# A change to a kernel

A Trainium2 kernel in raw Bass. Each change is traced through the code before it is run; then its result is given, and at the end why.

## The inputs

From the reference program:

~~~python
D_MODEL = 1024
BATCH = 1
SEQ = 512
DEPTH = 2
CHUNK = 64
Q_BLOCK = 128
EPS = 1e-6
D_PLE = 256
D_FF = 2816
A_HEADS = 8
A_KV_HEADS = 2
A_HEAD_DIM = 64
A_WINDOW = 128
A_WINDOW_CHUNKS = A_WINDOW // CHUNK
S5_CH = 256
S5_GROUP = 16
S5_GROUPS = S5_CH // S5_GROUP
S5_STATE = 64
C_HEADS = 8
C_HEAD_DIM = 64
C_Q_RANK = 256
C_KV_RANK = 128
IDX_HEADS = 4
IDX_DIM = 64
TOPK_MAX = 256
D_HEADS = 4
D_HEAD_DIM = 64
EV_WIDTHS = (A_HEADS * A_HEAD_DIM, A_KV_HEADS * A_HEAD_DIM, A_KV_HEADS * A_HEAD_DIM, S5_CH)
EV_IN = A_HEADS * A_HEAD_DIM + 2 * A_KV_HEADS * A_HEAD_DIM + S5_CH
EV_OUT = A_HEADS * A_HEAD_DIM + S5_CH
OD_WIDTHS = (C_Q_RANK, C_KV_RANK, IDX_DIM, IDX_HEADS,
             2 * D_HEADS * D_HEAD_DIM, 2 * D_HEADS * D_HEAD_DIM, 2 * D_HEADS * D_HEAD_DIM)
OD_IN = C_Q_RANK + C_KV_RANK + IDX_DIM + IDX_HEADS + 6 * D_HEADS * D_HEAD_DIM
OD_OUT = C_HEADS * C_HEAD_DIM + 2 * D_HEADS * D_HEAD_DIM
kernel_name = 'hybrid_streaming_encoder'
~~~

The reference program's inputs, by name, type and shape:

~~~text
x: float32 [1, 512, 1024]
p: float32 [2, 1, 512, 256]
norms: float32 [2, 4, 1024]
ffn_w_gate: float32 [2, 2, 1024, 2816]
ffn_w_up: float32 [2, 2, 1024, 2816]
ffn_w_down: float32 [2, 2, 2816, 1024]
ple_w_gate: float32 [2, 1024, 1024]
ple_w_proj: float32 [2, 256, 1024]
ev_w_in: float32 [1, 1024, 1024]
ev_w_out: float32 [1, 768, 1024]
a_sinks: float32 [1, 8]
s5_lam_re: float32 [1, 16, 64]
s5_lam_im: float32 [1, 16, 64]
s5_log_dt: float32 [1, 16]
s5_b_re: float32 [1, 16, 64, 16]
s5_b_im: float32 [1, 16, 64, 16]
s5_c_re: float32 [1, 16, 16, 64]
s5_c_im: float32 [1, 16, 16, 64]
s5_d: float32 [1, 16, 16]
s5_w_glu: float32 [1, 256, 256]
od_w_in: float32 [1, 1024, 1988]
od_w_out: float32 [1, 1024, 1024]
c_q_norm: float32 [1, 256]
c_kv_norm: float32 [1, 128]
c_w_uq: float32 [1, 256, 512]
c_w_uk: float32 [1, 128, 8, 64]
c_w_uv: float32 [1, 128, 8, 64]
c_w_qidx: float32 [1, 256, 256]
d_lam_q1: float32 [1, 64]
d_lam_k1: float32 [1, 64]
d_lam_q2: float32 [1, 64]
d_lam_k2: float32 [1, 64]
d_head_norm: float32 [1, 128]
final_norm: float32 [1024]
~~~

## The kernel

This version passes the check below. Parts that the changes do not touch are left out, as marked.

~~~python
from contextlib import ExitStack
import math
import concourse.bass as bass
from concourse import mybir
F32 = mybir.dt.float32
F32R = mybir.dt.float32r
I32 = mybir.dt.int32
ACT = mybir.ActivationFunctionType
ALU = mybir.AluOpType
AX_X = mybir.AxisListType.X
MULT, ADD, SUB = ALU.mult, ALU.add, ALU.subtract
P = 128
D = 1024
T = 512
FF = 2816
KD = D // P
NF = FF // P
# ... lines 18 to 25 left out
HD = 64
# ... lines 27 to 40 left out
PLAINS = (6, 4, 6, 4)
PLAIN_BANKS = ((0, 1), (2, 3), (5, 6), (0, 1), (2, 3), (0, 1))
SQUARED = (2, 6)
FAST_BEFORE = tuple(sum(NF - p for p in PLAINS[:f]) for f in range(4))
# ... lines 45 to 56 left out
CHOOSING = tuple(m for m in range(NQ) if (m + 1) * QB > KEEP)
# ... lines 58 to 60 left out
D_UNITS = 4 * NQ
# ... lines 62 to 70 left out
SELECTS = {4: 1, 6: 1, 7: 5, 8: 5, 9: 4, 10: 4, 11: 4, 12: 3, 13: 4, 14: 1}
# ... lines 72 to 95 left out
def encoder(nc, A, out):
    with ExitStack() as ctx:
# ... lines 98 to 105 left out
        at_x_lo = at_x + 4 * KD * T
        act_hi, at_hi = sb("act_hi", [P, NF * T], F32R)
# ... lines 108 to 128 left out
        def over(name, shape, where, dt=F32):
            return nc.alloc_sbuf_tensor_at(name, shape, dt, offset=where)
        free_hi, free_lo = at_hi + 8 * tile_bytes, at_lo + 8 * tile_bytes
# ... lines 132 to 136 left out
        prob = [over(f"prob{i}", [P, HEADS, P], a)
                for i, a in enumerate((free_lo + 24576, at_hi + 8192))]
# ... lines 139 to 143 left out
        sc_re = over("sc_re", [P, S5_J, S5_C], at_hi + 6 * tile_bytes)
        sc_im = over("sc_im", [P, S5_J, S5_C], at_hi + 7 * tile_bytes)
# ... lines 146 to 155 left out
        c_re = over("c_re", [P, S5_J, S5_P, S5_L], at_hi)
        c_im = over("c_im", [P, S5_J, S5_P, S5_L], at_hi + 4096)
        w_re = over("w_re", [P, S5_J, P], at_hi + 8192)
# ... lines 159 to 168 left out
        b_re, b_im, bb_re, bb_im, c0_re, c0_im, c_neg = (
            over(name, [P, S5_J, S5_P], at_x_lo + 4 * tile_bytes + 512 * i) for i, name in enumerate(
# ... lines 171 to 196 left out
                for m, a in zip(CHOOSING, (free_lo + 18432, free_lo + 16384, free_lo + 14336))]
        lam_vec = over("lam_vec", [P, 4, HD], free_lo + 19456)
        work = over("work", [P, T], free_lo + 20480)
        rank = over("rank", [P, T], free_lo + 22528)
        pt = over("pt", [P, 2, T], free_lo + 24576)
        relu = over("relu", [P, IDX, T], at_lo)
        lam_prod = over("lam_prod", [P, 2, HD], at_lo + 4 * tile_bytes)
        o_d = over("o_d", [P, 4, T], at_hi + 4 * tile_bytes)
        unused = over("unused", [P, 4, T], at_lo + 4 * tile_bytes)
        q_t = over("q_t", [P, 4, T], at_x)
        k_t = over("k_t", [P, 4, T], at_x + 8192)
        v_h = over("v_h", [P, 4, T], at_x_lo)
        sm = [over(f"sm{i}", [P, T], a) for i, a in enumerate(
            (at_t1, at_t1 + 2048, at_t2, at_t2 + 2048, at_square, at_square + 2048))]
# ... lines 211 to 217 stand in the diff
        xs_hi = over("xs_hi", [P, 4, KH, HALF], at_hi + 6 * tile_bytes, F32R)
        xs_lo = over("xs_lo", [P, 4, KH, HALF], at_hi + 14 * tile_bytes, F32R)
        corner_hi = over("corner_hi", [P, KH, HALF], at_hi + 2 * tile_bytes, F32R)
        corner_lo = over("corner_lo", [P, KH, HALF], at_hi + 4 * tile_bytes, F32R)
        part_sum = over("part_sum", [P, 4, T], at_x)
        p_raw = over("p_raw", [P, PLE_K, T], at_hi)
        p_hi = over("p_hi", [P, PLE_K, T], at_hi + 2 * tile_bytes, F32R)
        p_lo = over("p_lo", [P, PLE_K, T], at_hi + 4 * tile_bytes, F32R)
        result = over("result", [P, KD, T], free_lo)
        first_sq = over("first_sq", [P, KD, T], free_lo)
        ps = ctx.enter_context(nc.psum_tensor("ps", [P, 8, T], F32))
        scratch_u = nc.dram_tensor("scratch_u", [S5_G * S5_P, S5_L, S5_C], F32).ap()
        scratch_y = nc.dram_tensor("scratch_y", [S5_G * S5_P, S5_L, S5_C], F32).ap()
        raw_loaded = [sem(f"raw_loaded{i}") for i in range(SLOTS)]
        hi_ready = sem("hi_ready")
        split_ready = sem("split_ready")
        chunk_used = sem("chunk_used")
# ... lines 235 to 245 left out
        squared = sem("squared")
        rstd_ready = sem("rstd_ready")
        tile_done = sem("tile_done")
        z_ready = sem("z_ready")
        p_loaded = sem("p_loaded")
        p_hi_ready = sem("p_hi_ready")
        p_ready = sem("p_ready")
        ple_scaled = sem("ple_scaled")
        ple_gate = sem("ple_gate")
        ple_term = sem("ple_term")
        x_free = sem("x_free")
        stored = sem("stored")
        out_ready = sem("out_ready")
        end = {n: sem(f"end_{n}") for n in ("square", "sums", "std", "rstd", "diag", "spread",
                                            "copied", "gained", "out")}
        ffn_sems = {n: sem(f"ffn_{n}") for n in (
            "gate_scaled", "silu_done", "up_scaled", "prod_done", "act_hi_ready", "act_ready")}
        fast = {n: sem(f"fast_{n}") for n in (
            "blocks_loaded", "blocks_added",
            "x_gained", "x_normed", "x_sums", "x_hi", "x_ready", "w_sums", "t_hi",
            "t_ready", "product", "copied", "folded", "half_copied", "right_scaled")}
        tab = sem("tab")
        tab_act = sem("tab_act")
        tab_pe = sem("tab_pe")
        tab_taps = sem("tab_taps")
        tab_zero = sem("tab_zero")
        tab_c = sem("tab_c")
        tab_moved = sem("tab_moved")
        tab_in = sem("tab_in")
        glu_loaded = sem("glu_loaded")
        pads_ready = sem("pads_ready")
        u_moved = sem("u_moved")
        u_sorted = sem("u_sorted")
        y_moved = sem("y_moved")
        s5 = {n: sem(f"s5_{n}") for n in ("x_done", "step", "state_ready", "y_done", "y_copied",
                                          "skip_done", "gelu_done", "glu_done", "gate_ready",
                                          "prod_done", "hi_ready", "lo_ready")}
# ... lines 283 to 295 left out
        def turn_of(first, j, i=0):
            return i + (first + j) // SLOTS
        def split_hi(act, first, j, i=0):
# ... lines 299 to 302 left out
            if not isinstance(i, int) or first + 4 * i + j >= SLOTS:
                act.wait_ge(chunk_used, i * 4 + (first + j - SLOTS + 1))
            act.activation(w_hi[:, slot], raw[:, slot], ACT.Copy).then_inc(hi_ready, 1)
        def split_lo(dve, first, j, i=0):
# ... lines 307 to 311 left out
               .then_inc(split_ready, 1)
        def counted(each, f, i, b, n):
            return i * (2 * each) + (each * (b - PLAINS[f] + FAST_BEFORE[f]) + n)
        def sums_counted(f, i, b, n):
            done = 3 * FAST_BEFORE[f] - 2 * f
            if isinstance(i, int) and 2 * i + b < PLAINS[f] + 2:
                return done + 2 * (2 * i + b - PLAINS[f]) + n
            return i * 6 + (done + 3 * (b - PLAINS[f]) - 2 + n)
        def halves_of(first, b):
            turn = 2 * (first % SLOTS)
            t2 = (turn + 4) % (2 * SLOTS)
            t4 = t2 + 1 + b % 2
            return {"own": slice(turn, turn + 2), "B11": turn, "B21": turn + 1,
                    "T13": slice((turn + 2), (turn + 4)), "T1": turn + 2, "T3": turn + 3,
                    "T24": slice(t2, t4 + 1, t4 - t2), "T2": t2, "T4": t4,
                    "B22": (turn + 7) % (2 * SLOTS)}
        def banks_of(b):
            return ((5, 6, 7), (0, 1, 2))[b % 2]
        def loaded_sums(b):
            return other_sums[:] if b % 2 else w_sum[:, 0:2]
        def quarter(a, o):
            rows = slice(0, KH) if o == 4 else slice(KH, KD)
            return a[:, rows, slice(HALF, T) if o == 6 else slice(0, HALF)]
        def z_base(n):
            return 0 if n == 1 else EV_IN
        def tiles_before(n, k):
            return KD * (n - 1) + k + 1
        AFTER = 8
        POOL_OUT = 2
        def sums_before(n):
            return sum(KD - 1 if m == 0 else 2 * KD - 1 - GROUP * (m in SQUARED) for m in range(n))
        def squares_before(n):
            return KD + GROUP * SQUARED.index(n)
        def gained_lo(dve, n, k):
            dve.wait_ge(x_hi_ready, KD * n + k + 1)
# ... lines 347 to 351 left out
        def reciprocal_root(dve, n):
            dve.wait_ge(std_ready, n + 1)
            dve.reciprocal(rstd[:], std[:]).then_inc(rstd_ready, 1)
            dve.wait_ge(rstd_ready, n + 1)
# ... lines 356 to 362 left out
        def ffn_up_dve(dve, f, n, first):
            s = ffn_sems
            plain = PLAINS[f]
            pair = plain // 2
            def gate(t):
                dve.wait_ge(chunk_used, first + 2 * t + 1)
                dve.tensor_tensor(t1[:, t % 2], ps[:, PLAIN_BANKS[t][0]], rstd[:], MULT)\
                   .then_inc(s["gate_scaled"], 1)
            def up(t):
                dve.wait_ge(chunk_used, first + 2 * t + 2)
                dve.tensor_tensor(t2[:, t % 2], ps[:, PLAIN_BANKS[t][1]], rstd[:], MULT)\
                   .then_inc(s["up_scaled"], 1)
            def plain_product(t):
                dve.wait_ge(s["up_scaled"], t + 1 + NF * f)
                dve.wait_ge(s["silu_done"], t + 1 + NF * f)
                dve.tensor_tensor(act_f[:, t * T:(t + 1) * T], t2[:, t % 2], t1[:, t % 2], MULT)\
                   .then_inc(s["prod_done"], 1)
            def normalised(pair):
                rows = slice(2 * pair, 2 * pair + 2)
                dve.wait_ge(fast["x_gained"], KD * f + 2 * pair + 2)
                dve.tensor_tensor(xn[:, rows], xn[:, rows],
                                  rstd[:].unsqueeze(1).to_broadcast([P, 2, T]), MULT)\
                   .then_inc(fast["x_normed"], 1)
            def weight_sums(i, b):
                slot = slot_of(first, 2 * b)
                own = raw_half[:, 2 * slot:2 * slot + 4]
                for k in range(2):
                    dve.wait_ge(raw_loaded[slot + k], turn_of(first, 2 * b + k, i) * 16 + 16)
                dve.wait_ge(fast["blocks_added"], 32 * counted(1, f, i, b, 1))
                dve.tensor_tensor(w_sum[:, 2], loaded_sums(b)[:, 0], own[:, 3], ADD)\
                   .then_inc(fast["w_sums"], 1)
                dve.wait_ge(fast["w_sums"], counted(2, f, i, b, 1))
                dve.tensor_tensor(w_sum[:, 3], w_sum[:, 2], own[:, 1], ADD)\
                   .then_inc(fast["w_sums"], 1)
            def sums_lo(i, b, which):
                at = halves_of(first, b)[("T24", "T13")[which]]
                src = w_sum[:, 2:4] if which == 0 else loaded_sums(b)
                turned = isinstance(i, int) and 2 * i + b < plain + 2
                dve.wait_ge(fast["t_hi"], sums_counted(f, i, b, 2 - which if turned else 3))
                dve.tensor_tensor(wf_lo[:, at], src, wf_hi[:, at].bitcast(F32), SUB)\
                   .then_inc(fast["t_ready"], 1)
            def fourth_lo(i, b):
                at = halves_of(first, b)["T4"]
                dve.wait_ge(fast["t_hi"], sums_counted(f, i, b, 1))
                dve.tensor_tensor(wf_lo[:, at], w_sum[:, 3], wf_hi[:, at].bitcast(F32), SUB)
            def second_lo(i, b):
                at = halves_of(first, b)["T2"]
                dve.wait_ge(fast["t_hi"], sums_counted(f, i, b, 2))
                dve.tensor_tensor(wf_lo[:, at], w_sum[:, 2], wf_hi[:, at].bitcast(F32), SUB)\
                   .then_inc(fast["t_ready"], 1)
# ... lines 413 to 419 left out
            def gate_left(i, b):
                dve.wait_ge(fast["product"], counted(5, f, i, b, 4))
                dve.wait_ge(fast["copied"], counted(4, f, i, b, 1))
# ... lines 423 to 425 left out
                dve.wait_ge(fast["folded"], counted(1, f, i, b, 1))
                dve.tensor_tensor(t1[:, b % 2, 0:HALF], left[:, HALF:], t1[:, b % 2, 0:HALF],
                                  ADD).then_inc(s["gate_scaled"], 1)
            def gate_right(i, b):
                dve.wait_ge(fast["half_copied"], counted(1, f, i, b, 1))
                dve.tensor_tensor(t1[:, b % 2, HALF:], ps[:, banks_of(b)[0], 0:HALF],
                                  t1[:, b % 2, HALF:], ADD).then_inc(fast["right_scaled"], 1)
            def up_right(i, b):
                dve.wait_ge(fast["copied"], counted(4, f, i, b, 4))
                dve.tensor_tensor(t2[:, b % 2, HALF:], part_sum[:, 3, HALF:], part_sum[:, 1, HALF:],
                                  ADD)
            def up_left(i, b):
                dve.wait_ge(chunk_used, i * 4 + (first + 2 * b + 1))
                dve.tensor_tensor(t2[:, b % 2, 0:HALF], ps[:, banks_of(b)[2], 0:HALF],
                                  part_sum[:, 2, HALF:], ADD).then_inc(s["up_scaled"], 1)
            def product(i, b):
                dve.wait_ge(s["up_scaled"], i * 2 + (b + 1) + NF * f)
                dve.wait_ge(s["silu_done"], i * 2 + (b + 1) + NF * f)
                dve.scalar_tensor_tensor(out=act_f[:, bass.ds((i * 2 + b) * T, T)],
# ... lines 445 to 463 left out
            def residual_lo(o):
                dve.wait_ge(fast["x_hi"], 7 * f + o + 1)
                if o < 4:
                    dst, src, hi = xs_lo[:, o], x_sum[:, o], xs_hi[:, o]
                elif o == 4:
                    dst, src, hi = corner_lo[:], quarter(xn, o), corner_hi[:]
                else:
                    dst, src, hi = (quarter(a, o) for a in (x_lo, xn, x_hi))
                dve.tensor_tensor(dst, src, hi.bitcast(F32), SUB).then_inc(fast["x_ready"], 1)
            def opening_tile():
                weight_sums(pair, 1)
                gate_left(pair, 0)
                own_lo(pair, 1, 0)
                sums_lo(pair, 1, 1)
                up_right(pair, 0)
                sums_lo(pair, 1, 0)
                own_lo(pair, 1, 1)
                up_left(pair, 0)
                gate_right(pair, 0)
            def fast_tile(i, b):
                dve.wait_ge(fast["t_ready"], counted(2, f, i, b, 2))
                weight_sums(i, b + 1)
                product(i, b - 1)
                fourth_lo(i, b + 1)
                second_lo(i, b + 1)
                gate_left(i, b)
                own_lo(i, b + 1, 0)
                up_right(i, b)
                sums_lo(i, b + 1, 1)
                own_lo(i, b + 1, 1)
                up_left(i, b)
                gate_right(i, b)
# ... lines 496 to 506 left out
            def passage_of_six():
# ... lines 508 to 514 left out
                gate(0)
                up(0)
# ... lines 517 to 525 left out
                gate(1)
                up(1)
# ... lines 528 to 531 left out
                gate(2)
                up(2)
# ... lines 534 to 541 left out
                gate(3)
                up(3)
# ... lines 544 to 548 left out
                gate(4)
                up(4)
                sums_lo(3, 0, 1)
                plain_product(4)
                gate(5)
                sums_lo(3, 0, 0)
                up(5)
# ... lines 556 to 559 left out
            def passage_of_four():
# ... lines 561 to 563 left out
                gate(0)
                up(0)
# ... lines 566 to 573 left out
                gate(1)
                up(1)
# ... lines 576 to 585 left out
                gate(2)
                up(2)
                sums_lo(2, 0, 1)
                plain_product(2)
                gate(3)
                sums_lo(2, 0, 0)
                up(3)
# ... lines 593 to 596 left out
            if plain == 6:
# ... lines 598 to 601 left out
            fast_tile(pair, 1)
            with dve.Fori(pair + 1, NF // 2 - 1, 1) as i:
                fast_tile(i, 0)
                fast_tile(i, 1)
            fast_tile(NF // 2 - 1, 0)
            last_tile(NF // 2 - 1, 1)
        def down_dve(dve, n, first, steps, q, scale, after=None, early={}, beside=(), split=0, f=None):
            def update(k):
# ... lines 610 to 612 left out
                else:
                    dve.wait_ge(chunk_used, first + steps * (group + 1))
# ... lines 615 to 643 left out
        def ple_dve(dve, layer, n, first, last=False):
# ... lines 645 to 659 left out
            for j, what in enumerate(PLE_ORDER):
                if what != "G1":
                    split_lo(dve, first, AHEAD + j)
                if what[0] == "G":
# ... lines 664 to 670 left out
                    dve.wait_ge(chunk_used, first + j + 1)
                    if k >= GROUP:
                        dve.wait_ge(chunk_used, first + PLE_ORDER.index("P1") + 1)
# ... lines 674 to 687 left out
        def scale_tile(dve, n, first, j, bank, dsts):
            dve.wait_ge(chunk_used, first + j + 1)
            for dst, rows in dsts:
                last = dve.tensor_tensor(dst, ps[rows, bank], rstd[rows], MULT)
# ... lines 692 to 810 left out
        def s5_exp(do, dve, dst, src, n):
# ... lines 812 to 823 left out
            do(dve.tensor_tensor(dst, a, whole.bitcast(F32), MULT))
# ... lines 825 to 969 left out
        def od_dve(dve):
# ... lines 971 to 1057 left out
            def mask(u):
# ... lines 1059 to 1063 left out
                added = kept[CHOOSING.index(m)][:] if kind == "c" and m in CHOOSING \
# ... lines 1065 to 1067 left out
                for s in (2 * u, 2 * u + 1):
# ... lines 1069 to 1071 left out
                    dve.tensor_tensor_reduce(
                        out=sm[s % len(sm)][:, 0:keys], in0=ps[:, 2 + s % 2, 0:keys], in1=added,
# ... lines 1074 to 1102 left out
            def d_squares():
                dve.wait_ge(od_s["d_raw"], 5 * 4)
                sums = job[:, 2, 0:2 * D_UNITS:2]
                dve.tensor_tensor(stat[:, 5], sums, sums, MULT).then_inc(od_s["d_step"], 1)
# ... lines 1107 to 1116 left out
            def add_part(t):
# ... lines 1118 to 1120 left out
                else:
                    dve.wait_ge(chunk_used, STARTS[7] + 2 * group + 2)
# ... lines 1123 to 1125 left out
            def update(k):
# ... lines 1127 to 1130 left out
                else:
                    dve.wait_ge(chunk_used, STARTS[7] + 4 + 2 * group + 2)
# ... lines 1133 to 1137 left out
            for j in range(OD_IN):
# ... lines 1139 to 1156 left out
                for k, at in groups_of_chunk(j + 1).items():
                    ahead = min(left, at * SELECTS.get(j, 0) // 8)
                    select(ahead)
                    mask(k)
                    mix(k - 1)
                    left -= ahead
# ... lines 1163 to 1243 left out
        def _(sp):
            sp.dma_start(gains[:], A["gains"]).then_inc(gains_loaded, 16)
            for slot in range(SLOTS):
                sp.dma_start(raw[:, slot], A["weights"][slot]).then_inc(raw_loaded[slot], 16)
                if slot == 0:
                    sp.wait_ge(h_loaded[1], 16)
            sp.dma_start(s5_par[:], A["s5_par"]).then_inc(s5_loaded, 16)
            sp.dma_start(params[:], A["params"]).then_inc(param_loaded, 16)
            sp.dma_start(sc[:, SINKS], A["sinks"]).then_inc(param_loaded, 16)
            def load(place):
                sp.wait_ge(split_ready, place - SLOTS + 1)
                sp.dma_start(raw[:, place % SLOTS], A["weights"][chunk_at(place)])\
                  .then_inc(raw_loaded[place % SLOTS], 16)
            def load_turns(begin, end):
                with sp.Fori(begin, end, 1) as i:
                    for slot in range(SLOTS):
                        sp.wait_ge(split_ready, i * SLOTS + (slot - SLOTS + 1))
                        sp.dma_start(raw[:, slot], A["weights"][bass.ds(i * SLOTS + slot, 1)]
# ... lines 1262 to 1312 left out
                if k == 0:
                    pool.wait_ge(ssq_ready, n)
                    pool.tensor_tensor(sumsq[:], h[:, 0], h[:, 0], MULT).then_inc(sum_step, 1)
                    done += 1
                    continue
                if n in SQUARED and k >= GROUP:
                    pool.wait_ge(squared, squares_before(n) + k - GROUP + 1)
                else:
                    pool.tensor_tensor(square[:, k % 2], h[:, k], h[:, k], MULT)\
                        .then_inc(sum_step, 1)
                    done += 1
                    pool.wait_ge(sum_step, done)
                pool.tensor_tensor(sumsq[:], sumsq[:], square[:, k % 2], ADD).then_inc(sum_step, 1)
                done += 1
                pool.wait_ge(sum_step, done)
# ... lines 1328 to 1350 stand in the diff
        def s5_loads(pool):
            pool.wait_ge(chunk_used, STARTS[0] + FFN_UP)
            for dst, name in ((b_re, "s5_b_re"), (b_im, "s5_b_im"), (c0_re, "s5_c_re"),
                              (c0_im, "s5_c_im")):
                pool.dma_start(dst[:], A[name]).then_inc(tab_in, 16)
        def placed_zero(pool):
            pool.wait_ge(chunk_used, STARTS[0] + FFN_UP + NF // 2 + 6)
            pool.memset(placed[:], 0.0).then_inc(tab_zero, 1)
        def ev_pool(pool):
            pool.memset(k_pad[:, 0:CH], 0.0).then_inc(pads_ready, 1)
            pool.memset(v_pad[:, 0:CH], 0.0).then_inc(pads_ready, 1)
            pool.memset(s_re[:, :, 0:1], 0.0).then_inc(pads_ready, 1)
            pool.memset(s_im[:, :, 0:1], 0.0).then_inc(pads_ready, 1)
            for m in range(NQ):
                if m == 2:
                    pool.wait_ge(chunk_used, STARTS[2])
                    pool.dma_start(w_glu[:], A["w_glu"]).then_inc(glu_loaded, 16)
# ... lines 1368 to 1371 left out
        def load_embedding(pool, layer, segment):
            pool.wait_ge(chunk_used, STARTS[segment + 1] - NF // 2 + 3)
            pool.dma_start(p_raw[:], A["pT"][layer].rearrange("(k p) t -> p k t", p=P))\
                .then_inc(p_loaded, 16)
        def od_pool(pool):
            pool.wait_ge(chunk_used, STARTS[6])
            for dst, name in ((w_qidx, "w_qidx"), (w_uq, "w_uq"), (w_uk, "w_uk"), (w_uv, "w_uv"),
                              (lam_vec, "lam_vec")):
                pool.dma_start(dst[:], A[name]).then_inc(od_s["w_loaded"], 16)
# ... lines 1381 to 1405 left out
                pool.wait_ge(od_s["c_recip"], u - D_UNITS + 1)
                for s in (2 * u, 2 * u + 1):
                    buf = sm[s % len(sm)][:, 0:keys_of(u)]
                    pool.tensor_tensor(buf, buf, job[:, 3, s:s + 1].to_broadcast([P, keys_of(u)]),
                                       MULT).then_inc(od_s["c_normed"], 1)
                if 0 <= u - D_UNITS - 5 < 4:
                    d_scale(u - D_UNITS - 5)
        @block.gpsimd
        def _(pool):
            pool.memset(eps[:], EPS).then_inc(const_ready, 1)
            pool.memset(ones[:], 1.0).then_inc(const_ready, 1)
            pool.memset(minus[:], -1.0).then_inc(const_ready, 1)
            pool.memset(ident[:], 0.0).then_inc(const_ready, 1)
            pool.wait_ge(const_ready, 4)
# ... lines 1420 to 1443 stand in the diff
            sum_squares(pool, 8)
            for k in range(POOL_OUT):
                pool.tensor_scalar(result[:, k], h[:, k], gains[:, 8, k:k + 1], None, MULT)\
                    .then_inc(end["gained"], 1)
            pool.wait_ge(end["copied"], 1)
            pool.wait_ge(end["gained"], POOL_OUT)
            for k in range(POOL_OUT):
                pool.tensor_tensor(result[:, k], result[:, k], rstd[:], MULT)\
                    .then_inc(end["out"], 1)
        def root(act, n):
            act.wait_ge(ssq_ready, n + 1)
            act.activation(std[:], ps[:, 3 if n in (3, 7) else 4], ACT.Sqrt, bias=eps[:, 0:1],
                           scale=1.0 / D).then_inc(std_ready, 1)
        def gained_hi(act, n, k):
# ... lines 1458 to 1463 left out
        def act_high(act, f, t, first=None):
            span = slice(t * T, (t + 1) * T)
            act.wait_ge(ffn_sems["prod_done"], t + 1 + NF * f)
            if t >= 2:
                act.wait_ge(chunk_used, first - 1)
            act.activation(act_hi[:, span], act_f[:, span], ACT.Copy)\
               .then_inc(ffn_sems["act_hi_ready"], 1)
        def tile_squared(act, n, k):
            act.wait_ge(sum_step, sums_before(n) + min(2 * k - 3, k + 2))
            act.activation(square[:, k % 2], h[:, k], ACT.Square).then_inc(squared, 1)
        def ffn_up_act(act, f, n, first, split=True):
            s = ffn_sems
            plain = PLAINS[f]
            pair = plain // 2
            def silu(tile):
                act.wait_ge(s["gate_scaled"], tile + 1 + NF * f)
                act.activation(t1[:, tile % 2], t1[:, tile % 2], ACT.Silu).then_inc(s["silu_done"], 1)
            def gained(ks):
                if n == 0:
                    act.wait_ge(sum_step, KD - 1)
# ... lines 1484 to 1489 stand in the diff
                src = raw_half[:, 2 * slot:2 * slot + 2] if which == 0 else raw_half[:, 2 * slot + 3]
                act.wait_ge(raw_loaded[slot + which], turn_of(first, 2 * b + which, i) * 16 + 16)
                if isinstance(i, int) and 2 * i + b == plain:
                    act.wait_ge(chunk_used, first + 2 * plain - (3, 0)[which])
                elif which == 0:
                    act.wait_ge(fast["product"], counted(5, f, i, b - 1, 4))
                else:
                    act.wait_ge(chunk_used, i * 4 + (first + 2 * b - 1))
                act.activation(wf_hi[:, at], src, ACT.Copy).then_inc(hi_ready, 1)
            def sums_hi(i, b, which):
                at = halves_of(first, b)[("T24", "T13")[which]]
                src = w_sum[:, 2:4] if which == 0 else loaded_sums(b)
                if isinstance(i, int) and 2 * i + b == plain:
                    act.wait_ge(chunk_used, first + 2 * plain - (1, 2)[which])
                else:
                    act.wait_ge(fast["product"], counted(5, f, i, b - 1, (3, 5)[which]))
                if which == 0:
                    act.wait_ge(fast["w_sums"], counted(2, f, i, b, 2))
                else:
                    act.wait_ge(fast["blocks_added"], 32 * counted(1, f, i, b, 1))
                act.activation(wf_hi[:, at], src, ACT.Copy).then_inc(fast["t_hi"], 1)
            def fourth_hi(i, b):
                at = halves_of(first, b)["T4"]
                act.wait_ge(chunk_used, i * 4 + (first + 2 * b - 2))
                act.wait_ge(fast["w_sums"], counted(2, f, i, b, 2))
                act.activation(wf_hi[:, at], w_sum[:, 3], ACT.Copy).then_inc(fast["t_hi"], 1)
            def second_hi(i, b):
                at = halves_of(first, b)["T2"]
                act.wait_ge(fast["product"], counted(5, f, i, b - 1, 3))
                act.wait_ge(fast["w_sums"], counted(2, f, i, b, 1))
                act.activation(wf_hi[:, at], w_sum[:, 2], ACT.Copy).then_inc(fast["t_hi"], 1)
            def copy_part(i, b, which):
                bank = banks_of(b)[(0, 2, 0, 0)[which]]
                act.wait_ge(fast["product"], counted(5, f, i, b, (1, 2, 3, 5)[which]))
                act.wait_ge(s["up_scaled" if which else "gate_scaled"], i * 2 + b + NF * f)
                act.activation(part_sum[:, which, HALF:], ps[:, bank, 0:HALF],
                               ACT.Copy).then_inc(fast["copied"], 1)
# ... lines 1527 to 1529 left out
            def silu_right(i, b):
                act.wait_ge(chunk_used, i * 4 + (first + 2 * b + 2))
                act.wait_ge(s["prod_done"], i * 2 + (b - 1) + NF * f)
                act.activation(t1[:, b % 2, HALF:], ps[:, banks_of(b)[0], HALF:], ACT.Copy)\
                   .then_inc(fast["half_copied"], 1)
                act.wait_ge(fast["right_scaled"], counted(1, f, i, b, 1))
                act.activation(t1[:, b % 2, HALF:], t1[:, b % 2, HALF:], ACT.Silu)\
                   .then_inc(s["silu_done"], 1)
            def residual_hi(o):
                if o < 4:
                    act.wait_ge(fast["x_sums"], 4 * f + (1, 3, 3, 4)[o])
                    dst, src = xs_hi[:, o], x_sum[:, o]
                else:
                    if o == 4:
                        act.wait_ge(fast["x_normed"], 4 * f + 4)
                        dst = corner_hi[:]
                    else:
                        act.wait_ge(chunk_used, first + 2 * plain)
                        dst = quarter(x_hi, o)
# ... lines 1549 to 1554 stand in the diff
                own_hi(pair, 1, 0)
                copy_part(pair, 0, 3)
                sums_hi(pair, 1, 1)
# ... lines 1558 to 1565 stand in the diff
                fourth_hi(i, b + 1)
                second_hi(i, b + 1)
                own_hi(i, b + 1, 0)
                copy_part(i, b, 3)
# ... lines 1570 to 1575 stand in the diff
                act_high(act, f, 1)
                copy_part(i, b, 0)
                copy_part(i, b, 1)
                copy_part(i, b, 2)
                act.wait_ge(fast["product"], counted(5, f, i, b, 4))
                split_hi(act, first, FFN_UP)
                copy_part(i, b, 3)
                split_hi(act, first, FFN_UP + 1)
                silu_left(i, b)
                silu_right(i, b)
            def passage_of_six():
                if split:
                    split_hi(act, first, 2)
                    split_hi(act, first, 3)
                if n == 4:
                    root(act, n)
                    gained(range(KH))
                    split_hi(act, first, 4)
                    gained(range(KH, KD))
                elif n:
                    root(act, n)
                    split_hi(act, first, 4)
                    gained(range(KD))
                else:
                    split_hi(act, first, 4)
# ... lines 1601 to 1606 stand in the diff
                split_hi(act, first, 6)
                silu(1)
                split_hi(act, first, 7)
                for o in range(4):
                    residual_hi(o)
                silu(2)
                split_hi(act, first, 8)
                split_hi(act, first, 9)
                residual_hi(4)
                silu(3)
                split_hi(act, first, 10)
                split_hi(act, first, 11)
                own_hi(3, 0, 0)
                silu(4)
                sums_hi(3, 0, 1)
                silu(5)
                sums_hi(3, 0, 0)
                residual_hi(5)
                own_hi(3, 0, 1)
                residual_hi(6)
            def passage_of_four():
                split_hi(act, first, 2)
                split_hi(act, first, 3)
                if n == 4:
                    gained(range(2))
                root(act, n)
# ... lines 1633 to 1638 stand in the diff
                    residual_hi(o)
                silu(1)
                split_hi(act, first, 6)
                residual_hi(4)
                split_hi(act, first, 7)
                own_hi(2, 0, 0)
                silu(2)
                sums_hi(2, 0, 1)
                silu(3)
                sums_hi(2, 0, 0)
                residual_hi(5)
                own_hi(2, 0, 1)
                residual_hi(6)
            if plain == 6:
                passage_of_six()
            else:
# ... lines 1655 to 1664 stand in the diff
                split_hi(act, first, AHEAD + j)
                if f is not None:
                    for t in tiles_split(j):
                        act_high(act, f, t, first)
                if j in early:
                    early[j](act)
            for j in range(steps):
                split_hi(act, first, AHEAD + steps + j)
                if j < GROUP and n < NORMS - 1:
                    gained_hi(act, n, j)
                if after and j == at:
                    after(act)
            if then:
                then(act)
# ... lines 1679 to 1686 left out
        def ple_act(act, layer, n, first, last=False):
# ... lines 1688 to 1708 left out
            if n + 1 < NORMS - 1:
                act.wait_ge(chunk_used, first + len(PLE_ORDER))
                gained_hi(act, n + 1, KD - 1)
        def s5_turned_act(act):
            for half in range(4):
                act.wait_ge(tab_pe, half + 1)
                dst = (w_re, w_im)[half // 2]
                act.activation(dst[:, 4 * (half % 2):4 * (half % 2) + 4],
# ... lines 1717 to 1764 left out
        def ev_act(act):
# ... lines 1766 to 1778 left out
            def gate(t):
# ... lines 1780 to 1783 left out
            gate(0)
            out_hi(act, 3)
            gate(1)
# ... lines 1787 to 1790 left out
        def od_act(act):
# ... lines 1792 to 1813 left out
            def turned(u):
# ... lines 1815 to 1827 left out
                pair = slice(2 * (u % 2), 2 * (u % 2) + 2)
                act.activation(pt_c[:, pair, 0:keys], ps[:, 5:7, 0:keys], ACT.Copy)\
# ... lines 1830 to 1862 left out
            for j in range(OD_IN):
# ... lines 1864 to 1875 left out
                if j == 4:
                    act.wait_ge(od_s["ssq"], 2)
                    for i, (dst, width) in enumerate(((std, 2 * P), (sumsq, P))):
                        act.activation(dst[:], ps[:, 2 + i], ACT.Sqrt, bias=eps[:, 0:1],
# ... lines 1880 to 1922 left out
        def _(act):
            x_rows = A["xT"].rearrange("(k p) t -> p k t", p=P)
# ... lines 1925 to 1963 left out
            act.wait_ge(end["sums"], 1)
# ... lines 1965 to 1968 left out
        def in_chunk(pe, first, j, bank, i=0, n=None, rhs=(x_hi, x_lo), between=None, freed=None,
# ... lines 1970 to 1989 left out
            if rows[-1] == KD - 1:
                last.then_inc(chunk_used, 1)
        def down_chunk(pe, first, j, group, start, stop_, rhs_hi, rhs_lo, i=0, whole=True,
# ... lines 1993 to 2006 left out
            last.then_inc(chunk_used, 1)
# ... lines 2008 to 2013 left out
        def ffn_up_pe(pe, f, n, first):
# ... lines 2015 to 2021 left out
            plain = PLAINS[f]
            for j in range(2 if n == 4 else 0, 2 * plain):
# ... lines 2024 to 2048 left out
            def fast_tile(i, b):
                first_bank, left_bank, right_bank = banks_of(b)
                at = halves_of(first, b)
                def mixed(o):
                    return xs_hi[:, o], xs_lo[:, o]
                def unmixed(o):
                    if o == 4:
                        return corner_hi, corner_lo
                    return quarter(x_hi, o), quarter(x_lo, o)
                def both(o):
                    return x_parts[:, :, KH:KD, slice(HALF, T) if o == 6 else slice(0, HALF)]
                pe.wait_ge(split_ready, i * 4 + (first + 2 * b + 1))
                pe.wait_ge(fast["x_ready"], 7 * f + 5)
                pe.wait_ge(s["silu_done"], i * 2 + (b - 1) + NF * f)
                product(first_bank, at["B11"], *unmixed(4), True, False, fast["product"])
                turned = isinstance(i, int) and 2 * i + b < plain + 2
                pe.wait_ge(fast["t_ready"], counted(2, f, i, b, 1 if turned else 2))
                pe.wait_ge(s["up_scaled"], i * 2 + (b - 1) + NF * f)
                product(right_bank, at["T1"], *mixed(0), True, False, fast["product"])
                if turned:
                    pe.wait_ge(fast["t_ready"], counted(2, f, i, b, 2))
                pe.wait_ge(fast["copied"], counted(4, f, i, b, 1))
                product(first_bank, at["T2"], *mixed(1), False, False, fast["product"])
                pe.wait_ge(fast["x_ready"], 7 * f + 6)
                pe.wait_ge(s["gate_scaled"], i * 2 + (b - 1) + NF * f)
                paired(left_bank, at["B21"], both(5), True, True, fast["product"])
                pe.wait_ge(fast["copied"], counted(4, f, i, b, 3))
                product(first_bank, at["T3"], *mixed(2), False, False, fast["product"])
                pe.wait_ge(split_ready, i * 4 + (first + 2 * b + 2))
                product(right_bank, at["B22"], *mixed(3), False, True, chunk_used)
                pe.wait_ge(fast["x_ready"], 7 * f + 7)
                pe.wait_ge(fast["copied"], counted(4, f, i, b, 4))
                paired(first_bank, at["T4"], both(6), False, True, chunk_used)
            fast_tile(plain // 2, 0)
            fast_tile(plain // 2, 1)
            with pe.Fori(plain // 2 + 1, NF // 2, 1) as i:
                fast_tile(i, 0)
                fast_tile(i, 1)
        def down_pe(pe, first, steps, ready, between={}, tiles=None, inside={}):
            for group in range(2):
                begin = first + steps * group
                def rhs(a, m):
                    return lambda row: a[:, bass.ds((m * 2 + row) * T, T)]
# ... lines 2092 to 2104 left out
                if steps > 8:
                    with pe.Fori(0, 2, 1) as i:
# ... lines 2107 to 2118 left out
        def ffn_pe(pe, f, n, first, between={}):
# ... lines 2120 to 2124 left out
        def ple_pe(pe, layer, n, first):
            for j, what in enumerate(PLE_ORDER):
                k = int(what[1])
                if what[0] == "P":
# ... lines 2129 to 2142 left out
                    last.then_inc(chunk_used, 1)
# ... lines 2144 to 2171 left out
        def s5_taps_pe(pe):
            pe.wait_ge(tab, TAB["outputs"])
            pe.wait_ge(tab_act, 5)
            for j in range(S5_J):
                for whole in (False, True):
                    for part, (b, c0, c) in enumerate(((bb_re, c0_re, c_re), (bb_im, c0_im, c_im))):
                        for half in range(2):
                            rows = slice(S5_N * half, S5_N * half + S5_N)
                            dst = ps[0:S5_P, 4 + 2 * half + j // 4, (j % 4) * P:(j % 4 + 1) * P]
                            cols, x = (dst[:, 0:S5_P], c0[rows, j])
                            if whole:
                                cols, x = (dst[:, S5_P:], c[rows, j, :, 0:S5_L - 1]
# ... lines 2184 to 2212 left out
        def scores(pe, i):
# ... lines 2214 to 2217 left out
            for m in range(NQ):
                for kv in range(2):
                    rows = slice(HD * kv, HD * kv + HD)
                    for half in range(2):
                        n = 2 * m + half
                        dst = ps[HD * half:HD * half + HD, ev_bank(i) + kv, m * P:(m + 1) * P]
                        last = pe.matmul(dst, zq[rows, i, n * CH:(n + 1) * CH],
# ... lines 2225 to 2282 left out
        def od_pe(pe):
# ... lines 2284 to 2436 left out
            def out_tile(place, row0, d, bank, done):
                for m in range(2):
# ... lines 2439 to 2446 left out
                    if d == GROUP - 1:
                        last.then_inc(chunk_used, 1)
# ... lines 2449 to 2500 left out
        def _(pe):
# ... lines 2502 to 2537 left out
            last.then_inc(end["sums"], 1)
# ... lines 2539 to 2555 left out
def layout(np, x):
    g = {k: np.asarray(v) for k, v in x.items()}
    def ffn(i, j):
        gate, up = (_out_tiles(np, g[n][i, j]) for n in ("ffn_w_gate", "ffn_w_up"))
        both = np.stack([gate, up], 1).reshape(-1, P, BLOCKS, P)
        return [both, _row_pairs(np, g["ffn_w_down"][i, j])]
    def ple(i):
        gate = _out_tiles(np, g["ple_w_gate"][i])
        proj = _row_pairs(np, g["ple_w_proj"][i])
        return [np.stack([(gate if w[0] == "G" else proj)[int(w[1])] for w in PLE_ORDER])]
# ... lines 2566 to 2575 left out
    weights = np.concatenate(chunks, 0)
# ... lines 2577 to 2588 left out
    arrays = {
        "xT": g["x"][0].T, "pT": g["p"][:, 0].transpose(0, 2, 1), "weights": weights,
# ... lines 2591 to 2604 left out
def kernel(**inputs):
# ... lines 2606 to 2610 left out
    A = {k: nc.dram_tensor("in_" + k, v.shape, mybir.dt.from_np(v.dtype), kind="ExternalInput").ap()
         for k, v in arrays.items()}
    out = nc.dram_tensor("out", (D, T), F32, kind="ExternalOutput").ap()
    encoder(nc, A, out)
    r = run_bass_kernel_spmd(nc, [{"in_" + k: v for k, v in arrays.items()}], core_ids=[0])
    return np.ascontiguousarray(r.results[0]["out"].T).reshape(1, T, D)
~~~

## The check

Each version is built for the chip and then run in the instruction-level simulator with its race detector on. The run must end, and the outputs must be finite and agree with the reference within bounds. A version can fail by a data race, a semaphore race, a deadlock, NaN or inf, wrong values, a read of memory that it has not written, or a refusal by the build. The simulator fills memory that was never written with NaN and refuses most reads of bytes that still belong to an earlier tile. The race detector takes semaphore waits and drains, with what follows from them, as order. Queue order serves between TensorE's matmuls and transposes, except in the row-tile case below; on another engine it does not order a compute instruction's write after an earlier compute instruction's read, whatever the distance. It also counts as data races, when nothing orders them, two engines on one PSUM bank and 32-partition quadrant, reads included; two matmuls from different row tiles of one tiling mode into one bank and quadrant; and two Pool instructions in which different Q7 cores both read or both write the same 16 partitions, the cores being counted from each operand's start partition. A wait on an engine's compute instruction covers its earlier compute instructions. Most reads of SBUF or PSUM bytes last written under another tensor's name are refused, padding included.

## Change 1, to the kernel above

~~~diff
--- before.py
+++ after.py
@@ -211,7 +211,7 @@
         raw_half, wf_hi, wf_lo = (a[:].rearrange("p s (h b) f -> p (s h) (b f)", h=2)
                                   for a in (raw, w_hi, w_lo))
         w_sum = over("w_sum", [P, 4, T], at_square)
-        other_sums = over("other_sums", [P, 2, T], at_x_lo)
+        other_sums = over("other_sums", [P, 2, T], at_hi)
         act_f = over("act_f", [P, NF * T], at_lo)
         xn = over("xn", [P, KD, T], at_lo + 6 * tile_bytes)
         x_sum = over("x_sum", [P, 4, KH, HALF], at_lo + 14 * tile_bytes)
@@ -1328,23 +1328,15 @@
         def block_sums(pool, f, first):
             plain = PLAINS[f]
             pair = plain // 2
-            def sums(i, b, opening=False):
+            def sums(i, b):
                 dst = loaded_sums(b)
-                if opening:
-                    if b:
-                        pool.wait_ge(chunk_used, first + 2 * plain)
-                else:
-                    pool.wait_ge(fast["t_ready"], counted(2, f, i, b - 2, 2))
-                    pool.wait_ge(fast["w_sums"], counted(2, f, i, b - 2, 1))
-                gate, up = (A["weights"][bass.ds(i * 4 + (first + 2 * b + k), 1)]
-                            .rearrange("a p b f -> (a p) (b f)") for k in range(2))
-                pool.dma_start(dst[:, 0], gate[:, 0:T]).then_inc(fast["blocks_loaded"], 16)
-                pool.dma_start(dst[:, 1], up[:, T:]).then_inc(fast["blocks_loaded"], 16)
+                up = A["weights"][bass.ds(i * 4 + (first + 2 * b + 1), 1)]\
+                    .rearrange("a p b f -> (a p) (b f)")
                 pool.wait_ge(fast["blocks_loaded"], 32 * counted(1, f, i, b, 1))
                 pool.dma_start(dst[:, 0], up[:, 0:T], accum_op=ADD).then_inc(fast["blocks_added"], 16)
                 pool.dma_start(dst[:, 1], up[:, 0:T], accum_op=ADD).then_inc(fast["blocks_added"], 16)
-            sums(pair, 0, opening=True)
-            sums(pair, 1, opening=True)
+            sums(pair, 0)
+            sums(pair, 1)
             with pool.Fori(pair + 1, NF // 2, 1) as i:
                 sums(i, 0)
                 sums(i, 1)
@@ -1420,24 +1412,20 @@
             pool.affine_select(out=ident[:], in_=ident[:], compare_op=ALU.not_equal, fill=1.0,
                                base=0, pattern=[[-1, P]], channel_multiplier=1)\
                 .then_inc(const_ready, 1)
-            pool.wait_ge(rstd_ready, 1)
             block_sums(pool, 0, STARTS[0])
             s5_loads(pool)
             sum_squares(pool, 1, placed_zero)
             pool.wait_ge(chunk_used, STARTS[1])
             ev_pool(pool)
             sum_squares(pool, 2)
-            pool.wait_ge(rstd_ready, 3)
             block_sums(pool, 1, STARTS[3])
             load_embedding(pool, 0, 3)
             sum_squares(pool, 3)
             sum_squares(pool, 4)
-            pool.wait_ge(rstd_ready, 5)
             block_sums(pool, 2, STARTS[5])
             sum_squares(pool, 5)
             od_pool(pool)
             sum_squares(pool, 6)
-            pool.wait_ge(rstd_ready, 7)
             block_sums(pool, 3, STARTS[8])
             load_embedding(pool, 1, 8)
             sum_squares(pool, 7)
@@ -1484,6 +1472,16 @@
                 for k in ks:
                     act.activation(xn[:, k], h[:, k], ACT.Copy, scale=gains[:, n, k:k + 1])\
                        .then_inc(fast["x_gained"], 1)
+            def load_blocks(i, b):
+                gate, up = (A["weights"][bass.ds(i * 4 + (first + 2 * b + k), 1)]
+                            .rearrange("a p b f -> (a p) (b f)") for k in range(2))
+                dst = loaded_sums(b)
+                act.dma_start(dst[:, 0], gate[:, 0:T]).then_inc(fast["blocks_loaded"], 16)
+                act.dma_start(dst[:, 1], up[:, T:]).then_inc(fast["blocks_loaded"], 16)
+            def load_ahead(i, b):
+                act.wait_ge(fast["t_ready"], counted(2, f, i, b - 2, 2))
+                act.wait_ge(fast["w_sums"], counted(2, f, i, b - 2, 1))
+                load_blocks(i, b)
             def own_hi(i, b, which):
                 slot = slot_of(first, 2 * b)
                 at = halves_of(first, b)[("own", "B22")[which]]
@@ -1549,6 +1547,7 @@
                     src = quarter(xn, o)
                 act.activation(dst, src, ACT.Copy).then_inc(fast["x_hi"], 1)
             def opening_tile():
+                load_ahead(pair, 2)
                 copy_part(pair, 0, 0)
                 copy_part(pair, 0, 1)
                 copy_part(pair, 0, 2)
@@ -1558,8 +1557,9 @@
                 silu_left(pair, 0)
                 sums_hi(pair, 1, 0)
                 own_hi(pair, 1, 1)
+                load_ahead(pair, 3)
                 silu_right(pair, 0)
-            def fast_tile(i, b):
+            def fast_tile(i, b, ahead=True):
                 copy_part(i, b, 0)
                 copy_part(i, b, 1)
                 copy_part(i, b, 2)
@@ -1570,6 +1570,8 @@
                 sums_hi(i, b + 1, 1)
                 silu_left(i, b)
                 own_hi(i, b + 1, 1)
+                if ahead:
+                    load_ahead(i, b + 3)
                 silu_right(i, b)
             def last_tile(i, b):
                 act_high(act, f, 0)
@@ -1601,6 +1603,8 @@
                     split_hi(act, first, 5)
                     root(act, n)
                     gained(range(KD))
+                load_blocks(pair, 0)
+                load_blocks(pair, 1)
                 silu(0)
                 if n:
                     split_hi(act, first, 5)
@@ -1633,6 +1637,8 @@
                 gained(range(2 if n == 4 else 0, KH))
                 split_hi(act, first, 4)
                 gained(range(KH, KD))
+                load_blocks(pair, 0)
+                load_blocks(pair, 1)
                 silu(0)
                 split_hi(act, first, 5)
                 for o in range(4):
@@ -1655,10 +1661,12 @@
                 passage_of_four()
             opening_tile()
             fast_tile(pair, 1)
-            with act.Fori(pair + 1, NF // 2 - 1, 1) as i:
+            with act.Fori(pair + 1, NF // 2 - 2, 1) as i:
                 fast_tile(i, 0)
                 fast_tile(i, 1)
-            fast_tile(NF // 2 - 1, 0)
+            fast_tile(NF // 2 - 2, 0)
+            fast_tile(NF // 2 - 2, 1, ahead=False)
+            fast_tile(NF // 2 - 1, 0, ahead=False)
             last_tile(NF // 2 - 1, 1)
         def down_act(act, n, first, steps, after=None, at=AFTER, split=0, early={}, then=None, f=None):
             for j in range(split, steps):
~~~

### Trace

1. The diff, hunk by hunk.
 - `other_sums` moves from `at_x_lo` to `at_hi`: [P, 2, T] F32, 4096 bytes per partition.
 - Pool's `block_sums`: `opening` goes, with its `chunk_used` wait, the `t_ready` and `w_sums` waits and the two plain loads. The `blocks_loaded` wait and the two accumulating DMAs stay.
 - Pool's main stream: four waits on `rstd_ready` (1, 3, 5, 7) go.
 - ScalarE gains `load_blocks` (two plain DMAs, `blocks_loaded` +16 each) and `load_ahead` (waits on `t_ready`, `w_sums`, then `load_blocks`).
 - `opening_tile` gains `load_ahead(pair, 2)` and `load_ahead(pair, 3)`; `fast_tile` gains `load_ahead(i, b + 3)`; both passages gain `load_blocks(pair, 0)` and `load_blocks(pair, 1)` before `silu(0)`.
 - ScalarE's Fori ends one trip earlier, with tiles `NF // 2 - 2` peeled, `ahead=False` on the last ones.

2. Which loads are issued? NF = 22, so NF//2 = 11. With plain = 6, pair = 3: fast tiles are 6 to 21, 16 of them. The passage issues 6 and 7; `opening_tile` issues 8 (b=2) and 9 (b=3). `fast_tile(3, 1)` is tile 7 and issues b=4 at i=3, tile 10. The Fori runs i = 4..8, tiles 8 to 17, issuing 11 to 20. `fast_tile(9, 0)` is tile 18 and issues 21. Tiles 19 and 20 issue none. All of 6..21 are issued once, in order. For plain = 4, pair = 2: tiles 4, 5, then 6, 7, then tile 5 issues 8, Fori i = 3..8 (tiles 6..17) issues 9..20, tile 18 issues 21. Counts match Pool's 16 or 18 tiles.

3. Do the counts hold for b above 1? `counted(each, f, i, b, n)` is linear: `i * (2 * each) + each * (b - PLAINS[f] + FAST_BEFORE[f]) + n`, so (i, 3) equals (i+1, 1). The address `i * 4 + (first + 2 * b + k)` is linear in the same way. `loaded_sums(b)` uses `b % 2`: b=3 gives `other_sums`, b=4 gives `w_sum[:, 0:2]`; in the Fori, `fast_tile(i, 0)` calls b=3, `fast_tile(i, 1)` b=4. Parity agrees with the tile.

4. Does the slot's reuse wait cover its readers? `load_ahead(i, b)` waits for `t_ready` of tile b-2 at 2 and `w_sums` at 1 of tile b-2. For f=0, `load_ahead(3, 2)` targets tile 8: t_ready counted(2,0,3,0,2) = 12 + 2*(−6) + 2 = 2, w_sums counted(2,0,3,0,1) = 12 − 12 + 1 = 1. These are exactly the removed Pool waits, with the same arguments. The readers of tile 6's sums are VectorE `weight_sums` (`loaded_sums(b)[:, 0]`), `sums_lo(.., 1)`, and ScalarE `sums_hi(.., 1)`. Two t_ready per tile cover both `sums_lo`, and `sums_lo(i, b, 1)` waits for ScalarE's `t_hi`. In later tiles `second_lo` increments t_ready before `sums_lo(.., 1)`, so 2 comes with `sums_lo` 1. In the passage, `sums_lo(3, 0, 1)` precedes `sums_lo(3, 0, 0)`. All readers are covered.

5. Does ScalarE deadlock on `load_ahead`? In `opening_tile` the first wait needs tile 6's t_ready = 2, from VectorE `sums_lo(3, 0, 0)` in its passage, which needs t_hi from ScalarE `sums_hi(3, 0, 0)`, issued earlier in the ScalarE passage. What VectorE then needs of ScalarE, such as `silu_done`, `x_hi` and `hi_ready`, is all issued before. Fine. `load_ahead(3, 3)` stands after `sums_hi(pair, 1, 0)` and `own_hi(pair, 1, 1)` and waits for tile 7's t_ready: VectorE's order is `weight_sums(pair, 1)`, `gate_left`, `own_lo(.., 0)`, `sums_lo(pair, 1, 1)`, `up_right`, `sums_lo(pair, 1, 0)`. None needs `silu_right`. `gate_left` needs copied 1 from ScalarE, whose copy precedes `silu_left`. `up_right` needs copied 4, from `copy_part(pair, 0, 3)`, earlier. It closes.

6. In `fast_tile(i, b)`, `load_ahead(i, b + 3)` waits on tile b+1: its t_ready 2 comes from VectorE `sums_lo(i, b + 1, 1)`, after `gate_left`, `own_lo(.., 0)`, `up_right` of tile b. ScalarE has issued `sums_hi(i, b + 1, 1)` and `copy_part(i, b, 3)` before. `product(i, b - 1)` needs `silu_right` of b-1, in the previous tile. PE for tile b does not need tile b's `silu_right`. No cycle.

7. Does Pool's accumulate feed the right tile in time? `weight_sums(i, b + 1)` waits `blocks_added` for tile b+1, whose load was issued two tiles ahead. `sums_hi` on ScalarE waits on `blocks_added` for tile b+1, loaded at tile b-2: earlier on ScalarE. For tile 7, loaded in the passage. Pool waits `blocks_loaded >= 32 * counted(1, ...)`. Both loads of tiles 6 and 7 can be in flight together: tile 6's wait at 32 can be met by a mix of increments from tile 6's and tile 7's loads. HWDGE completion is not FIFO, and the Trainium skill's page on DMA says that two DMAs in flight sharing one semaphore let a wait pass early on the later one's completions.

8. Is that new? Before, Pool issued the two loads of a tile, waited for 32 × the count, which equals the total ever issued, then went on: no ambiguity. Now `load_blocks(pair, 0)` and `load_blocks(pair, 1)` stand side by side on ScalarE with no wait between, 64 increments pending, while Pool waits for 32 (f=0: counted(1,0,3,0,1) = 6 − 6 + 1 = 1). The 32 may come from any of the two tiles' four DMAs. This is a wait that different increments can meet. In steady state too: `load_ahead` for tile 9 waits on tile 7's t_ready, not on tile 8's load, so tiles 8 and 9 may be in flight together. Nothing orders the increments.

9. Could the wait be ordered by something? ScalarE between `load_blocks(pair, 0)` and `load_blocks(pair, 1)` has nothing. `blocks_loaded` is one semaphore in `fast`. The increments of tile 7's loads are unordered with Pool's wait for 32: a semaphore race by the check's definition. It would also be a data race on `dst[:, 0]`, since the accumulate could land before the plain load; but that rests on the same wait.

10. `blocks_added` as a further place: Pool queues tile 6's two accumulates, then waits on `blocks_loaded` for tile 7, then issues tile 7's. VectorE and ScalarE wait 32 then 64, with all four possibly in flight. In the old code the opening `b = 1` waited `chunk_used >= first + 2 * plain` before its loads, and later tiles waited on t_ready of b-2, so tiles b-1 and b could also overlap there in part. Did that pass? The old `sums(pair, 1)` wait was met after PE's plain chunks. ScalarE's wait for the first 32 could still stand open when tile 7's `blocks_added` increments arrived in the passing version.

11. That matters for step 8: does the detector accept in-queue order of one engine's DMA increments? The accumulates share the Pool queue (SWDGE). Between them stands Pool's wait on tile 7's loads, which covers plain loads and not the accumulates. As ScalarE's wait for tile 6 (32) can be open while tile 7's increments arrive, a check that took any such overlap as a race would refuse the kernel that passes. Step 9 therefore claimed too much: all `blocks_loaded` increments still come from one queue, ScalarE's, just as all `blocks_added` come from Pool's. On the silicon the hazard of step 7 is real; whether the simulator's detector raises it for one queue is not settled by the printed lines, and remains the main risk.

12. Does `other_sums` at `at_hi` collide? One tile is 2048 bytes, `act_hi` is 22 of them. `corner_hi` takes tiles 2 to 4, `corner_lo` 4 to 6, `xs_hi` 6 to 14, `xs_lo` 14 to 22. `other_sums` takes 0 to 2 exactly. The overlaps are `act_hi` tiles 0 and 1, `p_raw` and `c_re`.

13. `last_tile` runs `act_high(act, f, 0)` and `act_high(act, f, 1)`, without a `chunk_used` wait for t < 2, over the bytes that held tile 21's sums (odd, hence `other_sums`). Is VectorE's `sums_lo(10, 1, 1)` done? ScalarE's preceding `silu_right(10, 0)` waits `right_scaled`, incremented by `gate_right(10, 0)`, which VectorE issues after `weight_sums` and `sums_lo` of tile 21. A wait on an engine's compute instruction covers its earlier compute instructions. ScalarE's own `sums_hi(10, 1, 1)` read is covered as well, since that `sums_lo` waited on its `t_hi`. `act.wait_ge(fast["right_scaled"], counted(1, f, i, b, 1))` closes it.

14. Are the first loads safe without `rstd_ready`? Both passages put them after `root(act, n)`, whose `act.wait_ge(ssq_ready, n + 1)` follows the sums of all `h` tiles, and so the previous projection's matmuls. `w_sum[:, 0:2]` starts at `at_square`; Pool's last read of `square` comes before the sum that yields `ssq_ready`. Older users of `at_hi` (`c_re`, `p_raw`, an earlier `act_hi`) belong to segments whose results enter those sums. Some of their lines are left out.

15. Pool without its waits only waits on `blocks_loaded`, whose next increments need ScalarE in that segment. Later `square` writes by `sum_squares` wait for down-projection tiles, long after the last `w_sum` read. The new DMAs are F32 to F32, plain, on ScalarE: legal for HWDGE, and the accumulates stay on Pool.

16. Weighing. Indices, counts, buffer places and progress hold. The riskiest new access is the load into `other_sums` beside `act_hi`, closed by the `right_scaled` wait. What remains is `blocks_loaded` with two tiles in flight; the same pattern on `blocks_added` stands in the version that passes, so the likelier forecast is a pass, with a semaphore race as the alternative.

Verdict before the run: it passes the check (chance of passing: 60 in 100).

### Result

The version failed with a semaphore race.

~~~text
SemaphoreRace: Pool (I-3895) waits for semaphore $149 fast_blocks_loaded >= 32, which can be met by Activation (I-4552) (incremented it to 16), Activation (I-4553) (incremented it to 32) and also by Activation (I-4554) (incremented it to 48), Activation (I-4555) (incremented it to 64): on hardware the wait may pass after either.
~~~

## Trying a fix

Steps 7 to 9: Pool's 32 counts I-4552 and I-4553, `load_blocks(pair, 0)`; I-4554 and I-4555 are tile 7's. Each load must wait for the preceding tile's. `blocks_added` has the same slip: the moved loads likely ordered Pool's accumulates, so Pool must wait there.

~~~diff
--- before.py
+++ after.py
@@ -1336,4 +1336,5 @@
                 pool.dma_start(dst[:, 0], up[:, 0:T], accum_op=ADD).then_inc(fast["blocks_added"], 16)
                 pool.dma_start(dst[:, 1], up[:, 0:T], accum_op=ADD).then_inc(fast["blocks_added"], 16)
+                pool.wait_ge(fast["blocks_added"], 32 * counted(1, f, i, b, 1))
             sums(pair, 0)
             sums(pair, 1)
@@ -1477,4 +1478,6 @@
                             .rearrange("a p b f -> (a p) (b f)") for k in range(2))
                 dst = loaded_sums(b)
+                if b:
+                    act.wait_ge(fast["blocks_loaded"], 32 * counted(1, f, i, b - 1, 1))
                 act.dma_start(dst[:, 0], gate[:, 0:T]).then_inc(fast["blocks_loaded"], 16)
                 act.dma_start(dst[:, 1], up[:, T:]).then_inc(fast["blocks_loaded"], 16)
~~~

Every increment of tile n+1 on either semaphore now follows the 32 of tile n, which the waits counted, so no wait can be met by the wrong ones. Only `load_blocks(pair, 0)` has `b` zero, and earlier segments are drained before it. The new waits depend only on DMAs already issued or on Pool's own, so no cycle arises. The remaining risk is a data race on `at_hi` or `at_square` that the first message hid. Chance of passing: 77 in 100.

The patched version passed the check.

The run confirms that the two added waits together satisfy the check; the patched version was not run on a chip. The fault is cured with more order than needed. "Each load must wait for the preceding tile's" is too strong, since a semaphore per buffer would also separate the counts. Given up is the overlap of neighbouring tiles' loads, and of their accumulates. No run tested either wait alone, and no message named `blocks_added`, so the need for Pool's new wait is argued from the rule and not shown.

## Why change 1 failed

The check's semaphore-race rule decides: here, where every DMA adds the same 16, an increment that a wait did not count is safe only when ordered after that wait or after the increments it counted. Before the change, Pool waited for a tile's full total before issuing the next loads, which protected this line.

A chip would be exposed too. The Trainium skill's DMA page says that completion is not FIFO per issuing engine, and that a shared semaphore can let a wait pass early. An accumulate could then start before its plain load has landed. That outcome was not run.

The trace in hindsight. Step 8 had the fault, and step 11 talked it away: "all `blocks_loaded` increments still come from one queue". It granted the hazard on silicon but called the detector's answer unsettled. The check's text speaks to it: semaphore waits and drains count as order, and queue order serves between TensorE's matmuls and transposes, except in the row-tile case. A shared ScalarE queue supplies none for these increments.

Step 10 supplied the excuse, by analogy with `blocks_added`. In the passing kernel tile 7's accumulates stood behind a `chunk_used` wait and a completed pair of Pool's own loads. The change takes both away, so the old pass cleared neither `blocks_loaded` nor `blocks_added` in the new program. Step 11 also erred in saying that Pool's wait on tile 7's loads "covers plain loads and not the accumulates". By the same DMA page all 16 engines post an increment for a DMA issued from Pool, and each increment lands after every earlier write of its engine. In the passing kernel the full count of the later loads therefore covered the accumulates issued before them. Step 16 rests on that analogy.

Steps 2 and 3, on which loads are issued and with which counts, hold, but they cannot tell whose increments meet a wait.

To carry over. When DMA loads are moved ahead so that two buffers fill at once, compare each wait's value with all increments that may be pending on its semaphore. If the wait asks for less than that total, sharing an issuing queue does not say whose increments met it. Check also which other semaphore the moved loads, or the waits removed with them, kept in order.
